# A change to a kernel

A Trainium2 kernel in Tile. Each change is traced through the code before it is run; then its result is given, and at the end why.

## The inputs

From the reference program:

~~~python
D_MODEL = 1024
BATCH = 1
SEQ = 512
DEPTH = 1
DEC_BATCH = 8
DEC_SEQ = 4
PAST_LEN = 4096
PAGE_SIZE = 128
D_CONV = D_MODEL
CONV_K = 31
D_RNN = 5 * D_MODEL // 4
RNN_HEADS = 16
RNN_HEAD_DIM = D_RNN // RNN_HEADS
RNN_CONV_K = 4
RG_C = 8.0
D_FF = 4 * D_MODEL
D_PLE = 256
LN_EPS = 1e-5
DN_ALPHA = (2.0 * DEPTH) ** 0.25
DN_BETA = (8.0 * DEPTH) ** -0.25
OFF_A_VAL = 0
OFF_A_GATE = OFF_A_VAL + D_CONV
OFF_B_X = OFF_A_GATE + D_CONV
OFF_B_GATE = OFF_B_X + D_RNN
OFF_G_A = OFF_B_GATE + D_RNN
OFF_G_B = OFF_G_A + D_MODEL
D_IN = OFF_G_B + D_MODEL
kernel_name = 'conformer_rglru_hybrid_step'
~~~

The reference program's inputs, by name, type and shape:

~~~text
x_prompt: float32 [1, 512, 1024]
x_sample: float32 [8, 4, 1024]
state_conv_a: float32 [1, 8, 30, 1024]
state_conv_b: float32 [1, 8, 3, 1280]
state_h: float32 [1, 8, 1280]
p_prompt: float32 [1, 1, 512, 256]
p_sample: float32 [1, 8, 4, 256]
w_in: float32 [1, 1024, 6656]
w_dw_a: float32 [1, 31, 1024]
b_dw_a: float32 [1, 1024]
ln_a_g: float32 [1, 1024]
ln_a_b: float32 [1, 1024]
w_proj_a: float32 [1, 1024, 1024]
w_dw_b: float32 [1, 4, 1280]
b_dw_b: float32 [1, 1280]
w_rg_a: float32 [1, 16, 80, 80]
b_rg_a: float32 [1, 16, 80]
w_rg_x: float32 [1, 16, 80, 80]
b_rg_x: float32 [1, 16, 80]
rg_lam: float32 [1, 1280]
w_proj_b: float32 [1, 1280, 1024]
w_out: float32 [1, 1024, 1024]
ln1_g: float32 [1, 1024]
ln1_b: float32 [1, 1024]
w_ff1: float32 [1, 1024, 4096]
w_ff2: float32 [1, 4096, 1024]
w_ple_gate: float32 [1, 1024, 1024]
w_ple_proj: float32 [1, 256, 1024]
ln2_g: float32 [1, 1024]
ln2_b: float32 [1, 1024]
~~~

## The kernel

This version passes the check below.

~~~python
from collections import deque
from contextlib import ExitStack
import concourse.bass as bass
import concourse.tile as tile
from concourse import mybir
from concourse.masks import make_identity
from concourse._compat import with_exitstack
F32 = mybir.dt.float32
F32R = mybir.dt.float32r
AF = mybir.ActivationFunctionType
OP = mybir.AluOpType
AX = mybir.AxisListType
P = 128
SEQ, NB, NS = 512, 8, 4
T = SEQ + NB * NS
D, DR, DFF, DPLE = 1024, 1280, 4096, 256
HEADS, HD = 16, 80
CK, RK = 31, 4
EPS = 1e-5
ALPHA = 2.0 ** 0.25
PB = 256
HALVES = ((256, 288), (0, 256))
SLOTS = 71
RAW_BUFS = 3
SPLIT_BUFS = 4
LOAD_AHEAD = 4
HI_AHEAD = 3
LO_AHEAD = 2
LEAD = 2.0
CONV_DUE = 7
CB_DUE = 1
LNA_DUE = 2
RG0_DUE = 8
RG_PRIO = (1.5, 2.0)
ROOTS_AFTER = (0, 1)
ORDER = "a0 a1 a2 x0 x1 x2 a3 r0 g0 g1 g2 x3 x4 b0 b1 r1 g3 g4 b2 b3 c0 c1 c2 c3 p0 p1 p2 p3 q0 q1 q2 q3"
_PAR_A = ("b_dw_a", "ln_a_g", "ln_a_b", "ln1_g", "ln1_b")
_PAR_R = ("w_dw_b", "b_dw_b", "b_rg_a", "b_rg_x", "rg_lam", "state_h")
SPAN = (32, 112, 32, 112, 32)
RG_MOVES = (((1, 0, 80, 48),),
            ((0, 0, 0, 32), (2, 0, 112, 16)),
            ((1, 48, 0, 64), (3, 0, 64, 64)),
            ((2, 16, 0, 16), (4, 0, 96, 32)),
            ((3, 64, 0, 48),))
RG_COLS = (0, 896, 1280)
INF = float("inf")
def tname(x):
    return x.tensor.name
def width(ap):
    n = 1
    for d in ap.shape[1:]:
        n *= d
    return n
class Clocks:
    STEP = 0.13
    SETS = {AF.Sigmoid: 1, AF.Exp: 2, AF.Tanh: 2, AF.Sqrt: 3, AF.Gelu_apprx_tanh: 4}
    def __init__(self):
        self.t = dict.fromkeys("TVSGD", 0.0)
        self.ready, self.used, self.rings = {}, {}, {}
        self.set = None
        self.dma = 0.0
        self.end = 0.0
    def ring(self, tag, tile_, bufs):
        r = self.rings.setdefault(tag, [])
        if len(r) >= bufs:
            self.used[tname(tile_)] = self.used.get(r[-bufs], 0.0) + self.STEP
        r.append(tname(tile_))
    def cost(self, e, name, out, args, kw):
        n = width(out)
        if e == "T":
            return 0.23 if name == "transpose" else n / 2400.0
        if e == "V":
            if name == "tensor_reduce":
                n = width(args[0])
            rate = {"reciprocal": 6.4, "tensor_copy": 0.55, "tensor_scalar": 0.5, "memset": 0.02}.get(name, 1.04)
            return (0.02 if name == "memset" else 0.08) + n * rate / 1000.0
        if e == "S":
            t = 0.085 + 0.85 * n / 1000.0 + 0.095 * sum(hasattr(kw.get(k), "tensor") for k in ("bias", "scale"))
            new = self.SETS.get(args[1])
            if new and new != self.set:
                self.set = new
                t += 1.3
            return t
        return 0.11 + n * (2.2 if name in ("tensor_mul", "tensor_add") else 1.0) / 1000.0
    def op(self, e, name, out, args, kw):
        ins = [a for a in list(args) + list(kw.values()) if hasattr(a, "tensor")]
        o = tname(out)
        start = max([self.t[e], self.used.get(o, 0.0) if e != "T" or kw.get("start") or name == "transpose" else 0.0]
                    + [self.ready.get(tname(a), 0.0) for a in ins])
        if e == "D":
            self.t["D"] = start + 0.47
            self.dma = max(self.dma, start + 1.1) + width(out) * out.shape[0] * 4 / 360e3
            end = self.dma + 0.9
        else:
            end = self.t[e] = start + self.cost(e, name, out, args, kw)
        self.ready[o] = end + self.STEP
        for a in ins + [out]:
            self.used[tname(a)] = max(self.used.get(tname(a), 0.0), end)
        self.end = max(self.end, end)
class Engine:
    def __init__(self, clocks, key, eng):
        self.clocks, self.key, self.eng = clocks, key, eng
    def __getattr__(self, name):
        fn = getattr(self.eng, name)
        def call(out, *args, **kw):
            self.clocks.op(self.key, name, out, args, kw)
            return fn(out, *args, **kw)
        return call
@with_exitstack
def tile_hybrid_step(ctx: ExitStack, tc: tile.TileContext, I, O):
    nc = tc.nc
    ctx.enter_context(tc.manual_schedule())
    cpool = ctx.enter_context(tc.tile_pool(name="const", bufs=1))
    apool = ctx.enter_context(tc.tile_pool(name="act", bufs=SLOTS))
    wpool = ctx.enter_context(tc.tile_pool(name="wts", bufs=1))
    ppool = ctx.enter_context(tc.tile_pool(name="psum", bufs=1, space=bass.MemoryType.PSUM))
    def act(name, dt=F32):
        return apool.tile([P, T], dt, tag="act", name=name)
    def mm_psum(name):
        ps = ppool.tile([P, 1024], F32, tag="mm", name=name, bufs=3)
        clocks.ring("mm", ps, 3)
        return ps
    def misc_psum(name):
        ps = ppool.tile([P, 512], F32, tag="misc", name=name, bufs=2)
        clocks.ring("misc", ps, 2)
        return ps
    def tok(ps):
        return ps[:, PB:PB + T]
    def tokh(ps, h):
        o, n = HALVES[h]
        return ps[:, PB + o:PB + o + n]
    def cols(t, h):
        o, n = HALVES[h]
        return t[:, o:o + n]
    clocks = Clocks()
    TE, V, S, G, DMA = (Engine(clocks, k, e) for k, e in
                        zip("TVSGD", (nc.tensor, nc.vector, nc.scalar, nc.gpsimd, nc.sync)))
    ident = cpool.tile([P, P], F32, name="ident")
    make_identity(nc, ident)
    ones = cpool.tile([P, P], F32R, name="ones")
    eps_t = cpool.tile([P, 1], F32, name="eps_t")
    G.memset(eps_t, EPS)
    ones_f = cpool.tile([P, P], F32, name="ones_f")
    G.memset(ones_f, 1.0 / D)
    S.activation(ones, ones_f, AF.Copy)
    specs = []
    def w_spec(w, row0, nk, col0, ncol):
        src = w[row0:row0 + nk * P, col0:col0 + ncol].rearrange("(k p) m -> p k m", p=P)
        def load(raw):
            DMA.dma_start(raw[:, :nk * ncol].rearrange("p (k m) -> p k m", k=nk), src)
        specs.append((load, nk * ncol))
    def rg_spec(g, gate_, part):
        src = I["w_rg"][g, gate_, :, RG_COLS[part]:RG_COLS[part + 1]]
        n = RG_COLS[part + 1] - RG_COLS[part]
        if part:
            stacked.add(len(specs))
        specs.append((lambda raw: DMA.dma_start(raw[:, :n], src), n))
    raws, his, splits, held, fast, stacked = {}, {}, {}, set(), set(), set()
    state = {"next": 0, "loaded": 0, "hi": 0, "lo": 0, "done": 0}
    def load_raw():
        j = state["loaded"]
        raws[j] = wpool.tile([P, 1024], F32, tag="raw", name=f"raw{j}", bufs=RAW_BUFS)
        clocks.ring("raw", raws[j], RAW_BUFS)
        specs[j][0](raws[j])
        state["loaded"] += 1
    def parts(j, tag):
        if j in held:
            return [act(f"{tag}{j}_{i}", F32R)[:, :512] for i in range(2)]
        t = wpool.tile([P, 1024], F32R, tag=tag, name=f"{tag}{j}", bufs=SPLIT_BUFS)
        clocks.ring(tag, t, SPLIT_BUFS)
        return [t[:, :specs[j][1]]]
    def pieces(j, ts):
        w = specs[j][1] // len(ts)
        return [(t, raws[j][:, i * w:i * w + w]) for i, t in enumerate(ts)]
    def split_hi():
        j = state["hi"]
        his[j] = parts(j, "hi")
        for t, raw in pieces(j, his[j]):
            S.activation(t, raw, AF.Copy)
        state["hi"] += 1
    def split_lo():
        j = state["lo"]
        if j in stacked:
            hi = his.pop(j)
            rows = slice(64, 96)
            V.tensor_sub(hi[0][rows], raws[j][rows, :specs[j][1]], hi[0][rows].bitcast(F32))
            raws.pop(j)
            splits[j] = (hi, None)
            state["lo"] += 1
            return
        lo, hi = parts(j, "lo"), his.pop(j)
        for (t, raw), th_ in zip(pieces(j, lo), hi):
            V.tensor_sub(t, raw, th_.bitcast(F32))
        raws.pop(j)
        splits[j] = (hi, lo)
        state["lo"] += 1
    def in_buffers(j):
        return j - sum(1 for k in held if k < j)
    def may_split(j):
        return j in held or in_buffers(j) < in_buffers(state["done"]) + SPLIT_BUFS
    def stream(e, i):
        more = 2 if i in fast else 0
        if e == "D":
            j = state["loaded"]
            if j < len(specs) and j <= i + LOAD_AHEAD + more and j < state["lo"] + RAW_BUFS:
                return 0.0, load_raw
        if e == "S":
            j = state["hi"]
            if j < state["loaded"] and j <= i + HI_AHEAD + more and may_split(j):
                return clocks.ready[tname(raws[j])], split_hi
        if e == "V":
            j = state["lo"]
            if j < state["hi"] and j <= i + LO_AHEAD + more:
                return clocks.ready[tname(his[j][-1])], split_lo
        return None
    def next_chunk():
        i = state["next"]
        need(i)
        while state["lo"] <= i:
            for e in "DSV":
                it = stream(e, i)
                if it:
                    it[1]()
        state["next"] += 1
        fill()
        return splits.pop(i)
    def done(n=1):
        state["done"] += n
        fill()
    beside = []
    count = [0]
    class Seq:
        def __init__(self, prio, steps, due):
            self.prio, self.steps, self.due = prio, deque(steps), INF if due is None else due
            self.ready, self.last = 0.0, count[0]
        def when(self):
            r = self.ready
            for d in self.steps[0][2:]:
                r = max(r, d() if callable(d) else clocks.ready.get(tname(d), INF))
            return r
        def step(self):
            clocks.end = 0.0
            self.steps.popleft()[1]()
            count[0] += 1
            self.ready, self.last = clocks.end + clocks.STEP, count[0]
            if not self.steps:
                beside.remove(self)
    def put(prio, steps, due=None):
        count[0] += 1
        beside.append(Seq(prio, steps, due))
    def need(chunk):
        while True:
            q = [it for it in beside if it.due <= chunk]
            if not q:
                return
            it = min(q, key=lambda s_: (s_.when(), s_.prio, s_.last))
            assert it.when() < INF
            it.step()
    def fill():
        horizon = clocks.t["T"] + LEAD
        moved = True
        while moved:
            moved = False
            for e in "DSVGT":
                while clocks.t[e] < horizon:
                    now = clocks.t[e]
                    it = stream(e, state["next"] - 1)
                    if it and it[0] <= now:
                        it[1]()
                        moved = True
                        continue
                    best = None
                    for sq_ in beside:
                        if sq_.steps[0][0] == e:
                            w = sq_.when()
                            if w <= now:
                                k = (0, sq_.prio, sq_.last)
                            elif w < horizon and e != "T":
                                k = (1, w, sq_.prio)
                            else:
                                continue
                            if best is None or k < best[0]:
                                best = (k, sq_.step)
                    if it and it[0] < horizon and (best is None or (best[0][0] and it[0] <= best[0][1])):
                        best = (None, it[1])
                    if best is None:
                        break
                    best[1]()
                    moved = True
                    if e == "T":
                        break
    def mm(ps, w, c0, a, start, stop, halves=(0, 1), rows=P):
        passes = ((w[0], a[0]), (w[0], a[1]), (w[1], a[0])) if len(a) > 1 else ((w[0], a[0]),)
        for pi, (ww, aa) in enumerate(passes):
            c = c0 % 512 if len(ww) > 1 else c0
            for h in halves:
                TE.matmul(tokh(ps, h), ww[c0 // 512 if len(ww) > 1 else 0][:rows, c:c + P],
                                 cols(aa, h)[:rows], start=start and pi == 0, stop=stop and pi == len(passes) - 1)
    def plan(w, rows, col0, npair):
        for p in range(npair):
            for r in range(0, rows, 4 * P):
                w_spec(w, r, min(4, (rows - r) // P), col0 + 256 * p, 256)
    def pair(acts, mt0, evac, nkt=None):
        nkt = nkt or len(acts)
        pss = [mm_psum(f"ps{state['next']}_{j}") for j in range(2)]
        for k0 in range(0, nkt, 4):
            w = next_chunk()
            nk = min(4, nkt - k0)
            for j in range(2):
                for k in range(nk):
                    mm(pss[j], w, k * 256 + j * P, acts[k0 + k], k0 + k == 0, k0 + k == nkt - 1)
                    fill()
                if k0 + nk == nkt:
                    evac(mt0 + j, pss[j], None)
            state["done"] += 1
    def by_halves(acts, mt0, nmt, evac, between=None):
        nkt = len(acts)
        chunks = []
        nch = nkt // 4
        for h in range(2):
            for j in range(nmt):
                if h == 0 and j % 2 == 0:
                    for _ in range(nch):
                        chunks.append(next_chunk())
                ps = mm_psum(f"psq{state['next']}_{h}_{j}")
                for k in range(nkt):
                    mm(ps, chunks[(j // 2) * nch + k // 4], (k % 4) * 256 + (j % 2) * P, acts[k],
                       k == 0, k == nkt - 1, halves=(h,))
                    fill()
                evac(mt0 + j, ps, h)
                if h == 1 and j % 2:
                    done(nch)
                if between is not None:
                    between(h, j)
    def split_later(prio, src, name, done_, due, *deps):
        hi, lo = [], []
        def first():
            hi.append(act(name + "h", F32R))
            S.activation(hi[0], src, AF.Copy)
        def second():
            lo.append(act(name + "l", F32R))
            V.tensor_sub(lo[0], src, hi[0].bitcast(F32))
            done_((hi[0], lo[0]))
        put(prio, [("S", first) + deps, ("V", second)], due)
    def split_act(src, name, hi_eng=None, lo_eng=None):
        hi, lo = act(name + "h", F32R), act(name + "l", F32R)
        S.activation(hi, src, AF.Copy)
        (lo_eng or V).tensor_sub(lo, src, hi.bitcast(F32))
        return hi, lo
    w_in = I["w_in"][0]
    def plan_a(p):
        plan(w_in, D, 1024 + 256 * p, 1)
        plan(w_in, D, 256 * p, 1)
    def plan_rg(g):
        for gate_ in range(2):
            for part in range(2):
                rg_spec(g, gate_, part)
    PLANS = {"a": plan_a, "x": lambda p: plan(w_in, D, 2048 + 256 * p, 1), "g": lambda p: plan(w_in, D, 3328 + 256 * p, 1),
             "r": plan_rg, "b": lambda p: plan(w_in, D, 5632 + 256 * p, 1),
             "c": lambda p: plan(w_in, D, 4608 + 256 * p, 1),
             "p": lambda p: plan(I["w_proj_b"][0], DR, 256 * p, 1),
             "q": lambda p: plan(I["w_proj_a"][0], D, 256 * p, 1)}
    AT = {}
    for step in ORDER.split():
        AT[step] = len(specs)
        PLANS[step[0]](int(step[1]))
    RG_AT, PROJ_B, PROJ_A = (AT["r0"], AT["r1"]), AT["p0"], AT["q0"]
    OUT_AT = len(specs)
    plan(I["w_out"][0], D, 0, 4)
    held.update(range(OUT_AT + 4, OUT_AT + 10))
    fast.update(range(OUT_AT + 2, OUT_AT + 16))
    for j in range(2):
        w_spec(I["w_ple_proj"][0], 0, 2, 512 * j, 512)
    held.update(range(len(specs) + 4, len(specs) + 8))
    plan(I["w_ple_gate"][0], D, 0, 4)
    ff_order = [(1, 0), (1, 1), (2, 0), (1, 2), (2, 1), (1, 3), (2, 2), (2, 3)]
    for kind, q in ff_order:
        if kind == 1:
            plan(I["w_ff1"][0], D, 1024 * q, 4)
        else:
            for p in range(4):
                for r in range(2):
                    w_spec(I["w_ff2"][0], 1024 * q + 512 * r, 4, 256 * p, 256)
    held.update(range(len(specs) - 4, len(specs)))
    x = []
    x_raw = {}
    def load_x(cts):
        for ct in cts:
            x_raw[ct] = act(f"xr{ct}")
            DMA.dma_start(x_raw[ct], I["x"][P * ct:P * ct + P])
    def split_x(cts):
        for ct in cts:
            x.append(split_act(x_raw.pop(ct), f"x{ct}"))
    load_x([0])
    load_raw()
    load_x(range(1, 4))
    load_raw()
    load_x(range(4, 8))
    load_raw()
    split_hi()
    split_x([0])
    split_lo()
    split_x(range(1, 4))
    split_hi()
    split_lo()
    split_x(range(4, 8))
    names_a = _PAR_A
    NA = CK + len(names_a)
    par_a = cpool.tile([P, NA, 8], F32, name="par_a")
    ctx_a = [apool.tile([P, 2, NB, CK - 1 + NS], F32, tag="act", name=f"ctx_a{j}") for j in range(4)]
    R_OFF = {"w_dw_b": 24, "b_dw_b": 28, "b_rg_a": 29, "b_rg_x": 30, "rg_lam": 31, "state_h": 32}
    NR_ = 40
    par_r = cpool.tile([P, NR_, 10], F32, name="par_r")
    ctx_b = cpool.tile([P, 10, NB, RK - 1 + NS], F32, name="ctx_b")
    c2 = cpool.tile([P, 10], F32, name="c2")
    nc4 = cpool.tile([P, 10], F32, name="nc4")
    hl = cpool.tile([P, 10, 1 + NB], F32, name="hl")
    def A(name, ct):
        j = CK + names_a.index(name)
        return par_a[:, j, ct:ct + 1]
    def R(name, ct, k=0):
        j = R_OFF[name] + k
        return par_r[:, j, ct:ct + 1]
    stage = {}
    def load_params():
        for t, n in ((par_a, "par_a"), (par_r, "par_r")):
            DMA.dma_start(t, I[n])
    def load_states():
        for j in range(4):
            stage[j] = act(f"sst{j}")
            DMA.dma_start(stage[j][:, :2 * NB * (CK - 1)].rearrange("p (c r) -> p c r", c=2),
                              I["state_a"][:, 2 * j:2 * j + 2])
    def place_states():
        G.tensor_copy(ctx_b[:, :, :, 0:RK - 1], par_r[:, 0:24, :].rearrange("p (b r) c -> p c b r", r=RK - 1))
        for j in range(4):
            S.activation(ctx_a[j][:, :, :, 0:CK - 1],
                         stage[j][:, :2 * NB * (CK - 1)].rearrange("p (c b r) -> p c b r", c=2, r=CK - 1), AF.Copy)
    def param_math():
        lam = par_r[:, R_OFF["rg_lam"], :]
        def small(n):
            return cpool.tile([P, 10], F32, name=n)
        nl, al, e, d, z, z2, s = (small(n) for n in ("nl", "al", "e", "d", "z", "z2", "s"))
        V.tensor_scalar(nl, lam, -1.0, None, op0=OP.mult)
        V.tensor_max(al, lam, nl)
        S.activation(e, al, AF.Exp, scale=-1.0)
        V.tensor_scalar(d, e, 2.0, None, op0=OP.add)
        V.reciprocal(d, d)
        V.tensor_mul(z, e, d)
        V.tensor_mul(z2, z, z)
        V.tensor_scalar(s, z2, 1.0 / 19.0, 1.0 / 17.0, op0=OP.mult, op1=OP.add)
        for k in (15, 13, 11, 9, 7, 5, 3, 1):
            V.tensor_mul(s, s, z2)
            V.tensor_scalar(s, s, 1.0 / k, None, op0=OP.add)
        V.tensor_mul(s, s, z)
        V.tensor_scalar(nl, nl, 0.0, None, op0=OP.max)
        V.scalar_tensor_tensor(s, s, 2.0, nl, op0=OP.mult, op1=OP.add)
        V.tensor_scalar(c2, s, 4.0, None, op0=OP.mult)
        V.tensor_scalar(nc4, s, -8.0, None, op0=OP.mult)
    class Norm:
        def __init__(self, name, tiles, total):
            self.n, self.t, self.total = name, tiles, total
            self.mu, self.rs = {}, {}
            self.v = None
            self.s2 = None
            self.sq = {}
        def prep_hi(self, src, h):
            if self.s2 is None:
                self.s2 = (act(self.n + "sh", F32R), act(self.n + "sl", F32R))
            S.activation(cols(self.s2[0], h), cols(src, h), AF.Copy)
        def prep_lo(self, src, h):
            V.tensor_sub(cols(self.s2[1], h), cols(src, h), cols(self.s2[0], h).bitcast(F32))
        def mean_prep(self, h):
            self.prep_hi(self.total, h)
            self.prep_lo(self.total, h)
        def _mm(self, pair_, h, nm):
            ps = misc_psum(self.n + nm + str(h))
            o, n = HALVES[h]
            for i in range(2):
                TE.matmul(ps[:, :n], ones, cols(pair_[i], h), start=i == 0, stop=i == 1)
            return ps[:, :n]
        def mean_mm(self, h):
            self.mu[h] = self._mm(self.s2, h, "mu")
        def center(self, h, ct):
            if self.v is None:
                self.v = act(self.n + "v")
            d = cols(self.t[ct], h)
            V.tensor_sub(d, d, self.mu[h])
            if ct == 0:
                S.activation(cols(self.v, h), d, AF.Square)
            else:
                if (ct, "sq") not in self.sq:
                    self.sq[ct, "sq"] = act(f"{self.n}sq{ct}")
                S.activation(cols(self.sq[ct, "sq"], h), d, AF.Square)
        def add_sq(self, h, ct):
            if ct:
                V.tensor_add(cols(self.v, h), cols(self.v, h), cols(self.sq[ct, "sq"], h))
        def var_prep(self, h):
            self.prep_hi(self.v, h)
            self.prep_lo(self.v, h)
        def var_mm(self, h):
            ps = self._mm(self.s2, h, "va")
            S.activation(cols(self.v, h), ps, AF.Sqrt, bias=eps_t)
            V.reciprocal(cols(self.v, h), cols(self.v, h))
        def norm(self, h, ct, eng=None):
            d = cols(self.t[ct], h)
            (eng or V).tensor_mul(d, d, cols(self.v, h))
    sg, u, ca = [None] * 8, [None] * 8, [None] * 8
    sum_a = [None]
    out_a = {}
    todo = []
    def evac_gate_a(mt, ps, h):
        sg[mt] = act(f"sg{mt}")
        S.activation(sg[mt], tok(ps), AF.Sigmoid)
    def evac_val_a(mt, ps, h):
        u[mt] = act(f"u{mt}")
        V.tensor_mul(u[mt], tok(ps), sg[mt])
        sg[mt] = None
        G.tensor_copy(st_u[:, mt, :], u[mt][:, SEQ - (CK - 1):SEQ])
        G.tensor_copy(ctx_a[mt // 2][:, mt % 2, :, CK - 1:], u[mt][:, SEQ:].rearrange("p (b t) -> p b t", t=NS))
        todo.append(mt)
        if mt > 1:
            while todo:
                queue_conv_a(todo.pop(0))
    def queue_conv_a(ct):
        def wk(k):
            return par_a[:, k, ct:ct + 1]
        prod = {}
        def products():
            for t in range(NS):
                if t % 2 == 0:
                    prod[t // 2] = apool.tile([P, NB, 2, CK], F32, tag="act", name=f"prod{ct}_{t}")
                G.tensor_mul(prod[t // 2][:, :, t % 2, :], ctx_a[ct // 2][:, ct % 2, :, t:t + CK],
                             par_a[:, 0:CK, ct].unsqueeze(1).to_broadcast([P, NB, CK]))
        def reduce(t):
            cv = conv_s[:, ct, :].rearrange("p (b t) -> p b t", t=NS)
            V.tensor_reduce(cv[:, :, 2 * t:2 * t + 2], prod[t], op=OP.add, axis=AX.X)
        def first():
            ca[ct] = act(f"ca{ct}")
            S.activation(ca[ct][:, :SEQ], u[ct][:, :SEQ], AF.Identity, scale=wk(CK - 1), bias=A("b_dw_a", ct))
            S.activation(ca[ct][:, SEQ:], conv_s[:, ct, :], AF.Identity, bias=A("b_dw_a", ct))
        def tap(k):
            s = CK - 1 - k
            V.scalar_tensor_tensor(ca[ct][:, s:SEQ], u[ct][:, :SEQ - s], wk(k), ca[ct][:, s:SEQ],
                                   op0=OP.mult, op1=OP.add)
        def last():
            if sum_a[0] is None:
                sum_a[0] = act("sum_a")
                G.tensor_copy(sum_a[0], ca[ct])
            else:
                G.tensor_add(sum_a[0], sum_a[0], ca[ct])
        turn = lambda: 0.0 if len(summed) >= ct // 2 * 2 - 1 else INF
        steps = [("G", products, turn), ("V", lambda: reduce(0)), ("V", lambda: reduce(1)), ("S", first)]
        steps += [("V", lambda k=k: tap(k)) for k in range(CK - 1)]
        put(3 + 0.1 * (ct // 2), steps + [("G", last)] + [("V", lambda: summed.append(ct))],
            PROJ_A - CONV_DUE)
    summed = []
    conv_s = cpool.tile([P, 8, NB * NS], F32, name="conv_s")
    st_u = cpool.tile([P, 8, CK - 1], F32, name="st_u")
    def store_a():
        DMA.dma_start(O[2], st_u)
        for j in range(4):
            DMA.dma_start(O[5][:, 2 * j:2 * j + 2], ctx_a[j])
    load_params()
    load_raw()
    load_states()
    load_raw()
    def run_a(p):
        pair(x, 2 * p, evac_gate_a)
        pair(x, 2 * p, evac_val_a)
        if p == 0:
            place_states()
            param_math()
            while todo:
                queue_conv_a(todo.pop(0))
        if p == 3:
            put(5, [("D", store_a, st_u, *ctx_a)])
    bx, cb, cbs, gate, hb = [None] * 10, [None] * 10, [None] * 10, [None] * 10, [None] * 10
    def evac_bx(mt, ps, h):
        bx[mt] = act(f"bx{mt}")
        S.activation(bx[mt], tok(ps), AF.Copy)
        G.tensor_copy(ctx_b[:, mt, :, RK - 1:], bx[mt][:, SEQ:].rearrange("p (b t) -> p b t", t=NS))
        G.tensor_copy(tb[:, mt, :], bx[mt][:, SEQ - 3:SEQ])
        conv_b(mt)
        if mt % 2:
            conv_b_sample(mt - 1)
            for ct in (mt - 1, mt):
                put(1 + 0.01 * ct, [("V", lambda k=k, ct=ct: conv_tap_b(ct, k)) for k in range(RK - 1)]
                    + [("S", lambda ct=ct: split_hi_cb(ct), cb[ct]), ("V", lambda ct=ct: split_lo_cb(ct)),
                       ("D", lambda ct=ct: move_rows(ct))], RG_AT[ct // 5] - CB_DUE)
    spans = {}
    def move_rows(ct):
        b0 = ct // 5 * 5
        for m, d, r, n in RG_MOVES[ct - b0]:
            k = b0 + m
            if k not in spans:
                spans[k] = tuple(act(f"span{k}_{i}", F32R) for i in range(1 if SPAN[m] == 32 else 2))
            to = [(0, 0), (1, 0)] if len(spans[k]) > 1 else [(0, 0), (0, 32), (0, 64)]
            for i, (t, o) in enumerate(to):
                DMA.dma_start(spans[k][t][o + d:o + d + n].bitcast(F32), cbs[ct][i % 2][r:r + n].bitcast(F32))
    def split_hi_cb(ct):
        cbs[ct] = (act(f"cb{ct}h", F32R), act(f"cb{ct}l", F32R))
        S.activation(cbs[ct][0], cb[ct], AF.Copy)
    def split_lo_cb(ct):
        V.tensor_sub(cbs[ct][1], cb[ct], cbs[ct][0].bitcast(F32))
    def conv_tap_b(ct, k):
        s = RK - 1 - k
        V.scalar_tensor_tensor(cb[ct][:, s:SEQ], bx[ct][:, :SEQ - s], par_r[:, R_OFF["w_dw_b"] + k, ct:ct + 1], cb[ct][:, s:SEQ],
                               op0=OP.mult, op1=OP.add)
    def conv_b(ct):
        cb[ct] = act(f"cb{ct}")
        S.activation(cb[ct][:, :SEQ], bx[ct][:, :SEQ], AF.Identity, scale=R("w_dw_b", ct, RK - 1),
                     bias=R("b_dw_b", ct))
    def conv_b_sample(c0):
        ws = R_OFF["w_dw_b"]
        acc_, t = (cpool.tile([P, 2, NB, NS], F32, tag=f"cbs{i}", name=f"cbs{i}_{c0}", bufs=1) for i in range(2))
        for k in range(RK):
            w = par_r[:, ws + k, c0:c0 + 2].unsqueeze(2).unsqueeze(3).to_broadcast([P, 2, NB, NS])
            G.tensor_mul(t if k else acc_, ctx_b[:, c0:c0 + 2, :, k:k + NS], w)
            if k:
                G.tensor_add(acc_, acc_, t)
        for j in range(2):
            G.tensor_scalar(cb[c0 + j][:, SEQ:].rearrange("p (b t) -> p b t", t=NS), acc_[:, j], R("b_dw_b", c0 + j),
                            None, op0=OP.add)
    tb = cpool.tile([P, 10, RK - 1], F32, name="tb")
    def store_b():
        DMA.dma_start(O[3], tb)
        DMA.dma_start(O[6], ctx_b)
    def evac_bgate(mt, ps, h):
        gate[mt] = act(f"gate{mt}")
        S.activation(gate[mt], tok(ps), AF.Gelu_apprx_tanh)
    th, sq, aa, gg = ([None] * 10 for _ in range(4))
    def rg_group(g):
        b0 = 5 * g
        def prod(mt, w, isx):
            ps = mm_psum(f"rg{g}_{mt}_{isx}")
            ct = b0 + mt
            mm(ps, w[0], P * mt, cbs[ct], True, False)
            if mt % 2:
                mm(ps, w[0], 640 + P * (mt // 2), spans[ct], False, True, rows=112)
            else:
                mm(ps, w[1], P * (mt // 2), spans[ct], False, True, rows=96)
            if not isx:
                th[ct] = act(f"th{ct}")
                S.activation(th[ct], tok(ps), AF.Sigmoid, bias=R("b_rg_a", ct))
            else:
                gg[ct] = act(f"gg{ct}")
                S.activation(gg[ct], tok(ps), AF.Sigmoid, bias=R("b_rg_x", ct))
                G.tensor_mul(gg[ct], gg[ct], cb[ct])
            fill()
        def decay_act(mt):
            ct = b0 + mt
            aa[ct] = act(f"aa{ct}")
            S.activation(aa[ct], th[ct], AF.Exp, scale=nc4[:, ct:ct + 1])
            S.activation(th[ct], th[ct], AF.Tanh, scale=c2[:, ct:ct + 1])
        def roots(mt):
            ct = b0 + mt
            sq[ct] = th[ct]
            S.activation(sq[ct], th[ct], AF.Sqrt)
        def scan(mt):
            ct = b0 + mt
            t8 = cpool.tile([P, NB], F32, tag="t8", name=f"t8_{ct}", bufs=2)
            a0 = aa[ct][:, SEQ::NS]
            def last():
                V.tensor_tensor_scan(sq[ct], aa[ct], gg[ct], 0.0, op0=OP.mult, op1=OP.add)
                G.tensor_copy(hl[:, ct, :], sq[ct][:, SEQ - 1::NS])
                G.tensor_mul(gate[ct], gate[ct], sq[ct])
            def part(p):
                if p == 0:
                    hb[ct] = (act(f"hb{ct}h", F32R), act(f"hb{ct}l", F32R))
                    S.activation(hb[ct][0], gate[ct], AF.Copy)
                else:
                    V.tensor_sub(hb[ct][1], gate[ct], hb[ct][0].bitcast(F32))
            fns = [
                lambda: V.scalar_tensor_tensor(sq[ct], aa[ct], -2.0, sq[ct], op0=OP.add, op1=OP.mult),
                lambda: V.memset(sq[ct][:, 0:1], -1.0),
                lambda: V.tensor_scalar(aa[ct], aa[ct], -1.0, 1.0, op0=OP.mult, op1=OP.add),
                lambda: V.scalar_tensor_tensor(gg[ct], gg[ct], -1.0, sq[ct], op0=OP.mult, op1=OP.mult),
                lambda: V.tensor_mul(t8, a0, par_r[:, R_OFF["state_h"]:R_OFF["state_h"] + NB, ct]),
                lambda: V.tensor_add(gg[ct][:, SEQ::NS], gg[ct][:, SEQ::NS], t8),
                lambda: V.memset(a0, 0.0),
                last]
            due = PROJ_B + ct // 4 if g else RG_AT[1] + RG0_DUE
            put(RG_PRIO[g] + 0.01 * ct, [("V", f, aa[ct], sq[ct], gg[ct]) for f in fns]
                + [("S", lambda: part(0)), ("V", lambda: part(1))], due)
        for isx in (1, 0):
            w = [next_chunk(), next_chunk()]
            for mt in range(5):
                prod(mt, w, isx)
                if mt > 2:
                    done()
        def all_decays():
            for mt in range(5):
                decay_act(mt)
        def all_roots():
            for mt in range(5):
                roots(mt)
            for mt in range(5):
                scan(mt)
        firsts = []
        def first(mt):
            ct = b0 + mt
            V.scalar_tensor_tensor(aa[ct], aa[ct], 1.0, th[ct], op0=OP.add, op1=OP.mult)
            firsts.append(clocks.end)
        def all_firsts():
            for mt in range(5):
                put(RG_PRIO[g], [("V", lambda mt=mt: first(mt))], PROJ_B - 1 if g else RG_AT[1] + RG0_DUE)
        put(RG_PRIO[g] - 0.1, [("S", all_decays, th[b0 + 4]), ("V", all_firsts),
                               ("S", all_roots, lambda: firsts[-1] + 0.13 if len(firsts) == 5 else INF)],
            PROJ_B - 1 if g else RG_AT[1] + RG0_DUE)
    def run_x(p):
        pair(x, 2 * p, evac_bx)
        if p == 4:
            put(5, [("D", store_b, tb, ctx_b)])
    lna = Norm("lna", ca, None)
    cas = [None] * 8
    def lna_out(ct):
        y, s = [], []
        def act_part():
            y.append(act(f"lay{ct}"))
            s.append(act(f"las{ct}"))
            S.activation(y[0], ca[ct], AF.Identity, scale=A("ln_a_g", ct), bias=A("ln_a_b", ct))
            S.activation(s[0], y[0], AF.Sigmoid)
            G.tensor_mul(y[0], y[0], s[0])
        def part(p):
            if p == 0:
                cas[ct] = (act(f"cas{ct}h", F32R), act(f"cas{ct}l", F32R))
                S.activation(cas[ct][0], y[0], AF.Copy)
            else:
                V.tensor_sub(cas[ct][1], y[0], cas[ct][0].bitcast(F32))
        put(0.3 + 0.01 * ct, [("V", lambda: V.tensor_mul(ca[ct], ca[ct], lna.v)), ("S", act_part),
                              ("S", lambda: part(0)), ("V", lambda: part(1))], PROJ_A + ct // 4)
    def lna_steps():
        def start():
            lna.total = sum_a[0]
        def prep(f, h):
            return [("S", lambda: lna.prep_hi(f(), h)), ("V", lambda: lna.prep_lo(f(), h))]
        steps = [("V", start, lambda: 0.0 if len(summed) == 8 else INF)]
        for h in range(2):
            steps += prep(lambda: lna.total, h)
        steps += [("T", lambda: lna.mean_mm(0)), ("T", lambda: lna.mean_mm(1))]
        seq_ = [(h, ct) for ct in range(8) for h in range(2)]
        for i, (h, ct) in enumerate(seq_):
            steps.append(("V", lambda h=h, ct=ct: lna.center(h, ct)))
            if i > 1:
                steps.append(("V", lambda i=i: lna.add_sq(*seq_[i - 2])))
        steps += [("V", lambda: lna.add_sq(0, 7)), ("V", lambda: lna.add_sq(1, 7))]
        for h in range(2):
            steps += prep(lambda: lna.v, h)
        steps += [("T", lambda: lna.var_mm(0)), ("T", lambda: lna.var_mm(1))]
        put(0.2, steps + [("V", lambda: [lna_out(ct) for ct in range(8)])], PROJ_A - LNA_DUE)
    lna_steps()
    sb = [None] * 8
    def evac_gb(mt, ps, h):
        sb[mt] = act(f"sb{mt}")
        S.activation(sb[mt], tok(ps), AF.Sigmoid)
    def evac_projb(mt, ps, h):
        V.tensor_mul(sb[mt], tok(ps), sb[mt])
    def run_p(p):
        pair(hb, 2 * p, evac_projb, nkt=10)
        if p == 3:
            DMA.dma_start(O[4], hl)
    sa = [None] * 8
    def evac_ga(mt, ps, h):
        sa[mt] = act(f"sa{mt}")
        S.activation(sa[mt], tok(ps), AF.Sigmoid)
    mix = [None] * 8
    p_raw = []
    def load_rest():
        load_x(range(8))
        for t in range(2):
            p_raw.append(act(f"pr{t}"))
            DMA.dma_start(p_raw[t], I["p"][P * t:P * t + P])
    def evac_proja(mt, ps, h):
        V.tensor_mul(sa[mt], tok(ps), sa[mt])
        (G if mt < 6 else V).tensor_add(sa[mt], sa[mt], sb[mt])
        def keep(parts_):
            mix[mt] = parts_
        split_later(0.4 + 0.01 * mt, sa[mt], f"mix{mt}", keep, OUT_AT + mt // 4, sa[mt])
    def run_q(p):
        pair(cas, 2 * p, evac_proja, nkt=8)
        if p == 0:
            load_rest()
    runs = {"a": run_a, "x": run_x, "g": lambda p: pair(x, 2 * p, evac_bgate), "r": rg_group,
            "b": lambda p: pair(x, 2 * p, evac_gb), "c": lambda p: pair(x, 2 * p, evac_ga), "p": run_p,
            "q": run_q}
    for step in ORDER.split():
        runs[step[0]](int(step[1]))
    hb = cas = ca = None
    res = [None] * 8
    sum1 = act("sum1")
    def evac_out(mt, ps, h):
        if res[mt] is None:
            res[mt] = act(f"res{mt}")
        r, st = cols(res[mt], h), cols(sum1, h)
        V.scalar_tensor_tensor(r, cols(x_raw[mt], h), ALPHA, tokh(ps, h), op0=OP.mult, op1=OP.add)
        if mt == 0:
            G.tensor_copy(st, r)
        else:
            V.tensor_add(st, st, r)
    pin = []
    ln1 = Norm("ln1", res, sum1)
    x1 = [(act(f"x1h{c}", F32R), act(f"x1l{c}", F32R)) for c in range(8)]
    def center(n, h, cts):
        for ct in cts:
            n.center(h, ct)
            if ct:
                n.add_sq(h, ct - 1)
        if cts[-1] == 7:
            n.add_sq(h, 7)
    def finish1(h, cts, lo_cts):
        for ct in cts:
            ln1.norm(h, ct)
            r = cols(res[ct], h)
            S.activation(r, r, AF.Identity, scale=A("ln1_g", ct), bias=A("ln1_b", ct))
            S.activation(cols(x1[ct][0], h), r, AF.Copy)
        for ct in lo_cts:
            V.tensor_sub(cols(x1[ct][1], h), cols(res[ct], h), cols(x1[ct][0], h).bitcast(F32))
    def between1(h, j):
        if h == 0 and j in (3, 5):
            t = j // 2 - 1
            pin.append(split_act(p_raw[t], f"p{t}"))
        if h == 0 and j == 7:
            ln1.mean_prep(0)
        if h == 1:
            if j == 0:
                ln1.mean_mm(0)
            if j < 2:
                center(ln1, 0, ((0, 1, 2, 3), (4, 5, 6, 7))[j])
            if j == 1:
                ln1.var_prep(0)
            if j == 3:
                ln1.var_mm(0)
            if j > 2:
                finish1(0, range(2 * j - 6, min(8, 2 * j - 4)), range(max(0, 2 * j - 8), 2 * j - 6))
            if j == 7:
                ln1.mean_prep(1)
    by_halves(mix, 0, 8, evac_out, between1)
    pp = [None] * 8
    for j in range(2):
        w = next_chunk()
        for c in range(4):
            ps = mm_psum(f"pps{j}_{c}")
            for k in range(2):
                mm(ps, w, k * 512 + c * P, pin[k], k == 0, k == 1)
            i = 4 * j + c
            pp[i] = act(f"pp{i}")
            S.activation(pp[i], tok(ps), AF.Copy)
            if i == 1:
                ln1.mean_mm(1)
            if 1 <= i < 5:
                center(ln1, 1, (2 * i - 2, 2 * i - 1))
            if i == 4:
                ln1.var_prep(1)
            if i == 6:
                ln1.var_mm(1)
        done()
    acc = [act(f"acc{c}") for c in range(8)]
    def evac_ple(mt, ps, h):
        a = cols(acc[mt], h)
        S.activation(a, tokh(ps, h), AF.Sigmoid)
        V.tensor_mul(a, a, cols(pp[mt], h))
        V.scalar_tensor_tensor(a, cols(res[mt], h), ALPHA, a, op0=OP.mult, op1=OP.add)
    def between2(h, j):
        if h == 0 and j < 5:
            finish1(1, range(2 * j, min(8, 2 * j + 2)), range(max(0, 2 * j - 2), 2 * j))
    by_halves(x1, 0, 8, evac_ple, between2)
    res = pp = None
    hid = {}
    def evac_ff1(q):
        hid[q] = [None] * 8
        def f(mt, ps, h):
            t = act(f"ff{q}_{mt}")
            S.activation(t, tok(ps), AF.Relu)
            S.activation(t, t, AF.Square)
            hid[q][mt] = split_act(t, f"hid{q}_{mt}")
        return f
    def evac_ff2(mt, ps, h):
        a = acc[mt] if h is None else cols(acc[mt], h)
        V.tensor_add(a, a, tok(ps) if h is None else tokh(ps, h))
    yp = O[0]
    ys = O[1]
    rows = {}
    stats = {}
    def turn(ps, t, cts, c0):
        nr = P if t < 4 else 32
        for ct in cts:
            TE.transpose(ps[:nr, c0 + P * (ct % 4):c0 + P * (ct % 4) + P],
                                acc[ct][:, P * t:P * t + nr], ident)
        return ps[:nr, c0:c0 + 512]
    def span(ps, t, a, b):
        return ps[:P if t < 4 else 32, a:b]
    def row_stats(t, j, ps):
        nr = P if t < 4 else 32
        if t not in stats:
            stats[t] = (cpool.tile([P, 3, 6], F32, tag="bn", name=f"bn{t}", bufs=3),
                        cpool.tile([P, 2], F32, tag="mv", name=f"mv{t}", bufs=3))
        V.bn_stats(stats[t][0][:nr, j, :], ps)
    def row_scale(t, n):
        nr = P if t < 4 else 32
        bn, mv = stats[t]
        V.bn_aggr(mv[:nr], bn[:nr, 0:n])
        S.activation(mv[:nr, 1:2], mv[:nr, 1:2], AF.Sqrt, bias=eps_t[:nr])
        V.reciprocal(mv[:nr, 1:2], mv[:nr, 1:2])
    def row_out(t, j, ps, beside_vector=False):
        nr = P if t < 4 else 32
        mean, scale = stats[t][1][:nr, 0:1], stats[t][1][:nr, 1:2]
        c = slice(512 * j, 512 * j + 512)
        g, b = rows["g"][:nr, c], rows["b"][:nr, c]
        y = act(f"y{t}_{j}")[:nr, :512]
        if beside_vector:
            shift = cpool.tile([P, 1], F32, name=f"shift{t}")
            V.scalar_tensor_tensor(shift[:nr], mean, -1.0, scale, op0=OP.mult, op1=OP.mult)
            S.activation(y, ps, AF.Identity, scale=scale, bias=shift[:nr])
            G.tensor_mul(y, y, g)
            G.tensor_add(y, y, b)
        else:
            V.scalar_tensor_tensor(y, ps, mean, g, op0=OP.subtract, op1=OP.mult)
            V.scalar_tensor_tensor(y, y, scale, b, op0=OP.mult, op1=OP.add)
        DMA.dma_start((yp[P * t:P * t + P] if t < 4 else ys)[:, c], y)
    def tile_out(t):
        ps = mm_psum(f"yo{t}")
        parts = [turn(ps, t, range(4 * j, 4 * j + 4), 512 * j) for j in range(2)]
        for j in range(2):
            row_stats(t, j, parts[j])
        row_scale(t, 2)
        for j in range(2):
            row_out(t, j, parts[j])
    early = {}
    def between3(h, j):
        if h == 1 and j == 0:
            for nm in ("g", "b"):
                rows[nm] = wpool.tile([P, D], F32, tag="raw", name=f"rows_{nm}", bufs=RAW_BUFS)
                DMA.dma_start(rows[nm], I["ln2_" + nm].to_broadcast([P, D]))
        if h == 1 and j in (1, 3, 5):
            tile_out((4, 2, 3)[j // 2])
        if h == 1 and j == 4:
            for t in (0, 1):
                early[t] = turn(misc_psum(f"ye{t}"), t, range(4), 0)
                row_stats(t, 0, early[t])
    for kind, q in ff_order:
        if kind == 1:
            e = evac_ff1(q)
            for p in range(4):
                pair(x1, 2 * p, e)
        elif q < 3:
            for p in range(4):
                pair(hid[q], 2 * p, evac_ff2)
            hid[q] = None
        else:
            by_halves(hid[q], 0, 8, evac_ff2, between3)
    ps = mm_psum("yo01")
    for cts in (range(4, 7), range(7, 8)):
        for t in (0, 1):
            turn(ps, t, cts, 512 * t)
            row_stats(t, cts[0] // 3, span(ps, t, 512 * t + P * (cts[0] - 4), 512 * t + P * (cts[-1] - 3)))
    for t in (0, 1):
        row_scale(t, 3)
    row_out(0, 0, early[0], True)
    row_out(0, 1, span(ps, 0, 0, 512))
    row_out(1, 0, early[1])
    row_out(1, 1, span(ps, 1, 512, 1024))
_WEIGHTS = ("w_in", "w_proj_a", "w_proj_b", "w_out", "w_ff1", "w_ff2", "w_ple_gate",
            "w_ple_proj")
_OUTS = [(SEQ, D), (NB * NS, D), (P, 8, CK - 1), (P, 10, RK - 1), (P, 10, 1 + NB),
         (P, 8, NB, CK - 1 + NS), (P, 10, NB, RK - 1 + NS)]
def layout(inputs):
    import numpy as np
    n = {k: np.asarray(v) for k, v in inputs.items()}
    def per_channel(names, d):
        rows = np.concatenate([n[k].reshape(-1, d) for k in names])
        return rows.reshape(-1, d // P, P).transpose(2, 0, 1)
    out = {k: n[k] for k in _WEIGHTS}
    out["x"] = np.concatenate([n["x_prompt"].reshape(SEQ, D), n["x_sample"].reshape(-1, D)]).T
    out["p"] = np.concatenate([n["p_prompt"].reshape(SEQ, DPLE), n["p_sample"].reshape(-1, DPLE)]).T
    out["par_a"] = per_channel(("w_dw_a",) + _PAR_A, D)
    out["par_r"] = per_channel(("state_conv_b",) + _PAR_R, DR)
    out["state_a"] = n["state_conv_a"].reshape(NB * (CK - 1), 8, P).transpose(2, 1, 0)
    rg = out["w_rg"] = np.zeros((2, 2, P, RG_COLS[-1]), np.float32)
    for i, k in enumerate(("w_rg_x", "w_rg_a")):
        for g in range(2):
            w = np.zeros((640, 640), np.float32)
            for h in range(8):
                w[h * HD:h * HD + HD, h * HD:h * HD + HD] = n[k].reshape(HEADS, HD, HD)[g * 8 + h]
            for t in range(5):
                rg[g, i, :, P * t:P * t + P] = w[P * t:P * t + P, P * t:P * t + P]
                for m, d, r, rows in RG_MOVES[t]:
                    c = (640 if m % 2 else RG_COLS[1]) + P * (m // 2)
                    for o in (0,) if m % 2 else (0, 32, 64):
                        rg[g, i, o + d:o + d + rows, c:c + P] = w[P * t + r:P * t + r + rows, P * m:P * m + P]
    out["ln2_g"], out["ln2_b"] = n["ln2_g"], n["ln2_b"]
    return {k: np.ascontiguousarray(v) for k, v in out.items()}
def unlay(o):
    import numpy as np
    def rows(a, d):
        return np.ascontiguousarray(a.reshape(P, d // P, -1).transpose(2, 1, 0).reshape(-1, d))
    y, ys, ap, bp, h, as_, bs = o
    return (y.reshape(1, SEQ, D), ys.reshape(NB, NS, D), rows(ap, D)[None, None], rows(bp, DR)[None, None],
            rows(h[:, :, 0:1], DR)[None],
            rows(as_[..., NS:], D).reshape(1, NB, CK - 1, D), rows(bs[..., NS:], DR).reshape(1, NB, RK - 1, DR),
            rows(h[:, :, 1:], DR)[None])
def kernel(**inputs):
    import numpy as _np
    import concourse.bacc as _bacc
    from concourse.bass_utils import run_bass_kernel_spmd as _run
    nc = _bacc.Bacc("TRN2", target_bir_lowering=False, num_devices=1)
    arrays, ins = {}, {}
    for name, a in layout(inputs).items():
        arrays[f"in_{name}_dram"] = a
        ins[name] = nc.dram_tensor(f"in_{name}_dram", a.shape, F32, kind="ExternalInput").ap()
    outs = [nc.dram_tensor(f"out_{i}_dram", s, F32, kind="ExternalOutput").ap() for i, s in enumerate(_OUTS)]
    with tile.TileContext(nc) as tc:
        tile_hybrid_step(tc, ins, outs)
    r = _run(nc, [arrays], core_ids=[0])
    return unlay([_np.asarray(r.results[0][f"out_{i}_dram"]) for i in range(len(_OUTS))])
~~~

## The check

Each version is built for the chip and then run in the instruction-level simulator with its race detector on. The run must end, and the outputs must be finite and agree with the reference within bounds. A version can fail by a data race, a semaphore race, a deadlock, NaN or inf, wrong values, a read of memory that it has not written, or a refusal by the build. The simulator fills memory that was never written with NaN and refuses most reads of bytes that still belong to an earlier tile. Tile gives a tile its slot at its first write; tiles of one tag take their slots in the order in which the code first writes them, while other ready work may be reordered; a deadlock over slots is found when the kernel is built.

## Change 1, to the kernel above

~~~diff
--- before.py
+++ after.py
@@ -32,8 +32,8 @@
 LNA_DUE = 2
 RG0_DUE = 8
 RG_PRIO = (1.5, 2.0)
-ROOTS_AFTER = (0, 1)
-ORDER = "a0 a1 a2 x0 x1 x2 a3 r0 g0 g1 g2 x3 x4 b0 b1 r1 g3 g4 b2 b3 c0 c1 c2 c3 p0 p1 p2 p3 q0 q1 q2 q3"
+LN1_PRIO = 0.1
+ORDER = "a0 a1 a2 x0 x1 x2 a3 r0 g0 g1 g2 x3 x4 b0 b1 r1 g3 g4 b2 b3 c0 c1 c2 c3 p0 p1 p2 p3 s0 q0 q1 q2 q3"
 _PAR_A = ("b_dw_a", "ln_a_g", "ln_a_b", "ln1_g", "ln1_b")
 _PAR_R = ("w_dw_b", "b_dw_b", "b_rg_a", "b_rg_x", "rg_lam", "state_h")
 SPAN = (32, 112, 32, 112, 32)
@@ -318,6 +318,8 @@
         chunks = []
         nch = nkt // 4
         for h in range(2):
+            if h:
+                need(state["next"] - 0.5)
             for j in range(nmt):
                 if h == 0 and j % 2 == 0:
                     for _ in range(nch):
@@ -359,7 +361,8 @@
              "r": plan_rg, "b": lambda p: plan(w_in, D, 5632 + 256 * p, 1),
              "c": lambda p: plan(w_in, D, 4608 + 256 * p, 1),
              "p": lambda p: plan(I["w_proj_b"][0], DR, 256 * p, 1),
-             "q": lambda p: plan(I["w_proj_a"][0], D, 256 * p, 1)}
+             "q": lambda p: plan(I["w_proj_a"][0], D, 256 * p, 1),
+             "s": lambda p: w_spec(I["w_ple_proj"][0], 0, 2, 512 * p, 512)}
     AT = {}
     for step in ORDER.split():
         AT[step] = len(specs)
@@ -369,9 +372,11 @@
     plan(I["w_out"][0], D, 0, 4)
     held.update(range(OUT_AT + 4, OUT_AT + 10))
     fast.update(range(OUT_AT + 2, OUT_AT + 16))
-    for j in range(2):
-        w_spec(I["w_ple_proj"][0], 0, 2, 512 * j, 512)
-    held.update(range(len(specs) + 4, len(specs) + 8))
+    late_s = [p for p in range(2) if f"s{p}" not in AT]
+    for p in late_s:
+        PLANS["s"](p)
+    PLE_AT = len(specs)
+    held.update(range(PLE_AT + 4, PLE_AT + 8))
     plan(I["w_ple_gate"][0], D, 0, 4)
     ff_order = [(1, 0), (1, 1), (2, 0), (1, 2), (2, 1), (1, 3), (2, 2), (2, 3)]
     for kind, q in ff_order:
@@ -759,17 +764,34 @@
         pair(hb, 2 * p, evac_projb, nkt=10)
         if p == 3:
             DMA.dma_start(O[4], hl)
+        if p == 1:
+            load_p()
+            split_p()
     sa = [None] * 8
     def evac_ga(mt, ps, h):
         sa[mt] = act(f"sa{mt}")
         S.activation(sa[mt], tok(ps), AF.Sigmoid)
     mix = [None] * 8
     p_raw = []
-    def load_rest():
-        load_x(range(8))
+    pin, pp = [], [None] * 8
+    def load_p():
         for t in range(2):
             p_raw.append(act(f"pr{t}"))
             DMA.dma_start(p_raw[t], I["p"][P * t:P * t + P])
+    def split_p():
+        for t in range(2):
+            split_later(0.5, p_raw[t], f"p{t}", pin.append, AT.get("s0", OUT_AT + 8), p_raw[t])
+    def run_s(p):
+        w = next_chunk()
+        for c in range(4):
+            ps = mm_psum(f"pps{p}_{c}")
+            for k in range(2):
+                mm(ps, w, k * 512 + c * P, pin[k], k == 0, k == 1)
+            i = 4 * p + c
+            pp[i] = act(f"pp{i}")
+            S.activation(pp[i], tok(ps), AF.Copy)
+            fill()
+        done()
     def evac_proja(mt, ps, h):
         V.tensor_mul(sa[mt], tok(ps), sa[mt])
         (G if mt < 6 else V).tensor_add(sa[mt], sa[mt], sb[mt])
@@ -779,10 +801,10 @@
     def run_q(p):
         pair(cas, 2 * p, evac_proja, nkt=8)
         if p == 0:
-            load_rest()
+            load_x(range(8))
     runs = {"a": run_a, "x": run_x, "g": lambda p: pair(x, 2 * p, evac_bgate), "r": rg_group,
             "b": lambda p: pair(x, 2 * p, evac_gb), "c": lambda p: pair(x, 2 * p, evac_ga), "p": run_p,
-            "q": run_q}
+            "q": run_q, "s": run_s}
     for step in ORDER.split():
         runs[step[0]](int(step[1]))
     hb = cas = ca = None
@@ -797,73 +819,42 @@
             G.tensor_copy(st, r)
         else:
             V.tensor_add(st, st, r)
-    pin = []
     ln1 = Norm("ln1", res, sum1)
     x1 = [(act(f"x1h{c}", F32R), act(f"x1l{c}", F32R)) for c in range(8)]
-    def center(n, h, cts):
-        for ct in cts:
-            n.center(h, ct)
-            if ct:
-                n.add_sq(h, ct - 1)
-        if cts[-1] == 7:
-            n.add_sq(h, 7)
-    def finish1(h, cts, lo_cts):
-        for ct in cts:
-            ln1.norm(h, ct)
+    def norm1(h):
+        def affine(ct):
             r = cols(res[ct], h)
             S.activation(r, r, AF.Identity, scale=A("ln1_g", ct), bias=A("ln1_b", ct))
             S.activation(cols(x1[ct][0], h), r, AF.Copy)
-        for ct in lo_cts:
+        def low(ct):
             V.tensor_sub(cols(x1[ct][1], h), cols(res[ct], h), cols(x1[ct][0], h).bitcast(F32))
+        def tail():
+            for ct in range(8):
+                put(LN1_PRIO + 0.001 * ct, [("V", lambda ct=ct: ln1.norm(h, ct)), ("S", lambda ct=ct: affine(ct)),
+                                            ("V", lambda ct=ct: low(ct))], due)
+        due = PLE_AT + (7.5 if h else 0)
+        steps = [("S", lambda: ln1.prep_hi(sum1, h)), ("V", lambda: ln1.prep_lo(sum1, h)),
+                 ("T", lambda: ln1.mean_mm(h))]
+        for ct in range(8):
+            steps.append(("V", lambda ct=ct: ln1.center(h, ct)))
+            if ct > 1:
+                steps.append(("V", lambda ct=ct: ln1.add_sq(h, ct - 1)))
+        steps += [("V", lambda: ln1.add_sq(h, 7)), ("S", lambda: ln1.prep_hi(ln1.v, h)),
+                  ("V", lambda: ln1.prep_lo(ln1.v, h)), ("T", lambda: ln1.var_mm(h)), ("V", tail)]
+        put(LN1_PRIO, steps, due)
     def between1(h, j):
-        if h == 0 and j in (3, 5):
-            t = j // 2 - 1
-            pin.append(split_act(p_raw[t], f"p{t}"))
-        if h == 0 and j == 7:
-            ln1.mean_prep(0)
-        if h == 1:
-            if j == 0:
-                ln1.mean_mm(0)
-            if j < 2:
-                center(ln1, 0, ((0, 1, 2, 3), (4, 5, 6, 7))[j])
-            if j == 1:
-                ln1.var_prep(0)
-            if j == 3:
-                ln1.var_mm(0)
-            if j > 2:
-                finish1(0, range(2 * j - 6, min(8, 2 * j - 4)), range(max(0, 2 * j - 8), 2 * j - 6))
-            if j == 7:
-                ln1.mean_prep(1)
+        if j == 7:
+            norm1(h)
     by_halves(mix, 0, 8, evac_out, between1)
-    pp = [None] * 8
-    for j in range(2):
-        w = next_chunk()
-        for c in range(4):
-            ps = mm_psum(f"pps{j}_{c}")
-            for k in range(2):
-                mm(ps, w, k * 512 + c * P, pin[k], k == 0, k == 1)
-            i = 4 * j + c
-            pp[i] = act(f"pp{i}")
-            S.activation(pp[i], tok(ps), AF.Copy)
-            if i == 1:
-                ln1.mean_mm(1)
-            if 1 <= i < 5:
-                center(ln1, 1, (2 * i - 2, 2 * i - 1))
-            if i == 4:
-                ln1.var_prep(1)
-            if i == 6:
-                ln1.var_mm(1)
-        done()
+    for p in late_s:
+        run_s(p)
     acc = [act(f"acc{c}") for c in range(8)]
     def evac_ple(mt, ps, h):
         a = cols(acc[mt], h)
         S.activation(a, tokh(ps, h), AF.Sigmoid)
         V.tensor_mul(a, a, cols(pp[mt], h))
         V.scalar_tensor_tensor(a, cols(res[mt], h), ALPHA, a, op0=OP.mult, op1=OP.add)
-    def between2(h, j):
-        if h == 0 and j < 5:
-            finish1(1, range(2 * j, min(8, 2 * j + 2)), range(max(0, 2 * j - 2), 2 * j))
-    by_halves(x1, 0, 8, evac_ple, between2)
+    by_halves(x1, 0, 8, evac_ple)
     res = pp = None
     hid = {}
     def evac_ff1(q):
~~~

### Trace

1. The hunks, in order.
 - Constants: `ROOTS_AFTER` goes (nothing reads it), `LN1_PRIO` arrives, `ORDER` gains `s0` between `p3` and `q0`.
 - `by_halves`: `need(state["next"] - 0.5)` before the second half.
 - `PLANS["s"]`: w_ple_proj chunks. `late_s` and `PLE_AT` shift the `held` indices.
 - `run_p`: at p == 1, `load_p`/`split_p`, tag "act" (2 raw, 4 split tiles).
 - `run_s`: pps tiles of tag "mm", four pp tiles per call.
 - `run_q`: only `load_x`.
 - `norm1`: LN1 becomes queued steps, using tags "misc" and "act". `finish1`, `between2`, the old body of `between1` and the fixed pp loop go.

2. Chunk order against consumption. `AT["s0"]` is the spec just before `q0`, so `late_s` = [1]. `OUT_AT`..+7 is w_out, `OUT_AT+8` is s1, and `PLE_AT` = `OUT_AT+9`. `run_s(0)` takes one chunk after p3's three; `run_s(1)` takes `OUT_AT+8` after the out halves. Each `next_chunk` therefore meets its own spec. s0 is not held: its list has one tile and c0 = k*512 + c*128 ends at 1024. s1 is held: two tiles of 512, selected by `c0 // 512`. Both address correctly.

3. Split buffers. The PLE gate needs eight chunks alive at once. `held` covers `OUT_AT+4..9`, which now includes `PLE_AT`, and `PLE_AT+4..7`. That leaves `PLE_AT+1..3` in the ring of four. `may_split(PLE_AT+1)` compares against done = `OUT_AT+9`: difference 0 < 4; the last gives 2. `next_chunk` cannot spin.

4. Is `pin` complete and in order? `split_later` is due at `AT["s0"]`, and `run_s(0)` opens with `next_chunk`, whose `need` runs all due steps, so both entries exist. p0's DMA is modelled first, its S step has the earlier `when`, and ties go to the smaller `last`; its V step, which appends, precedes p1's. pp[0..3] come from s0 and pp[4..7] from s1, before `evac_ple`.

5. Shifted due points. `PROJ_A` is one spec later relative to p. Convolutions are due at `PROJ_A-7`, now p2's first chunk, and `lna` at p3's last. Both precede `q0`, and `lna_out` keeps due `PROJ_A + ct // 4`. In `need`, a step with `when` INF loses to the steps that unlock it. The assert holds.

6. LN1 order. Half 0 steps: prep, mean_mm, centers, adds, var, `tail`. Adds run 1..6 inside the loop (ct 2 to 7 adds ct-1) and 7 after it, so all seven squares enter v. `tail` puts eight sequences with the same due, and `need` re-reads `beside` each time round. Half 0 is due `PLE_AT`, forced by the first gate chunk. Half 1 is due `PLE_AT+7.5`; at the second half next = `PLE_AT+8`, so 7.5 <= 7.5 forces it. In the out halves the same call is `need(OUT_AT+7.5)`, which leaves half 0 of LN1 queued. Every x1 and res read follows its write.

7. Could the two halves mix? s2, v and sq are shared tiles, but columns are 256..543 and 0..255, disjoint. mean_mm and var_mm write "misc" tiles, separate banks from the "mm" group they may interrupt. The Trainium skill states that `first_mm` clears only the bank and quadrants it writes, so the interrupted sum survives. One bank holds 288 fp32. Center reads one PSUM operand on VectorE, which is legal.

8. Slots of "act", 71. During p2/p3: hb 20, sb 8, sa 8, ca 8, `lna`'s s2, v and sq up to 10, ctx_a 4, sum 1, pin 4 to 6: about 65. Later in `lna_out`: 36 + up to 24 + v 1 + 4 = 65. These fit.

9. End of out half 0: mix 16, x_raw 8, res 8, sum1 1, pin 4, pp 4, held 6 × 4 = 24, total 65. s2 makes 67; v and seven sq would make 75. Does this block for ever? x_raw frees one per `evac_out` of half 1. Each center step waits for its Square in the clock model, roughly 0.9 us, plus an add; a j takes 2.56 us. mean_mm falls late in j = 0. Approximate issue: center 0..2 before evac 0 (70, then 69), center 3, 4 before evac 1 (71, then 70), center 5, 6 before evac 2 (72).

10. At that overflow, sq6's Square waits on ScalarE. VectorE's next instructions are add 5, whose sq5 has a slot, and evac 2, which allocates nothing; evac 2 frees x_raw[2] and Square proceeds. add 6, the only dependent, comes after center 7. The same holds for sq7 with evac 3. ScalarE's split_hi of `OUT_AT+10`, `+11` is opened by done after j = 1 and issues ahead of those Squares, so no VectorE lo is trapped. It is a stall, with margin of about one center.

11. x1 tiles begin near j = 5, live about 70. PE's matmuls of j = 5 depend on no blocked tile: the "mm" ring has three, and j = 2 is evacuated. They free chunks 4 and 5, eight slots. j = 7 frees eight more. The earlier version already ran at this level: 71 at centering and 72 at j = 4, rescued by the same PE release, which agrees with `SLOTS = 71`.

12. PLE half 0: res 8, x1 16, pp 8, acc 8, held PLE chunks 5 × 4 = 20, s2 2, v 1, sq 7 = 70; pin, mix, x_raw and s1 are gone after `run_s(1)`, and sum1 after LN1's prep of half 1. It fits by one.

13. Forecast. No data order is broken; Tile derives waits from the accesses. The riskiest point is slot pressure in out half 1, where sq6 waits for a slot; evac 2 stands before add 6 on VectorE and closes it. That rests on estimated timing, so a slot deadlock is the residual risk. A pass is expected.

Verdict before the run: it passes the check (chance of passing: 77 in 100).

### Result

The version deadlocked.

~~~text
DeadlockException: Deadlock detected!
Tile raw94_5995 (needed by I-5996, InstDMACopy from kernel.py::107) is waiting for a slot of tag 'raw' of pool 'wts' (bufs=3); all of that tag's slots are held by raw91_5753, raw92_5769, raw93_5825.
Tile ln1sq6_5965 (needed by I-5966, InstActivation from kernel.py::107) is waiting for a slot of tag 'act' of pool 'act' (bufs=71); all of that tag's slots are held by hi85_0_5602, hi85_1_5603, hi86_0_5659, hi86_1_5660, hi87_0_5663, hi87_1_5664, hi88_0_5726, hi88_1_5727, hi89_0_5746, hi89_1_5747, hi90_0_5774, hi90_1_5775, ln1sh_5887, ln1sl_5888, ln1sq1_5916, ln1sq2_5919, ln1sq3_5926, ln1sq4_5942, ln1sq5_5955, ln1v_5912, lo85_0_5667, lo85_1_5668, lo86_0_5677, lo86_1_5678, lo87_0_5695, lo87_1_5696, lo88_0_5739, lo88_1_5740, lo89_0_5765, lo89_1_5766, lo90_0_5787, lo90_1_5788, mix0h_5166, mix0l_51 [cut]
Tile psq89_1_5_6070 (needed by I-6071, InstMatmult from kernel.py::107) is waiting for a slot of tag 'mm' of pool 'psum' (bufs=3); all of that tag's slots are held by psq89_1_2_5969, psq89_1_3_6008, psq89_1_4_6040.
If the tiles on a line above must be live at the same time, raise bufs= for their tag or give some of them another tag.
  line 1002, in kernel: with tile.TileContext(nc) as tc:
~~~

## Trying a fix

`ln1sq6` is the 72nd "act" tile (holder list cut): mix 16, `x_raw` 6 after two evacuations, res 8, sum1, pin 4, pp 4, held chunks 85..90 24, s2 2, v 1, sq1..5. Its Square blocks ScalarE until `evac_out` 2 frees `x_raw[2]`. `load_raw` of raw94 needs `state["lo"]` past 91; 5970..5994 cannot hold j = 2's 24 matmuls and that evacuation, so lo91 precedes it on VectorE. raw91 is still held, so VectorE has stopped there or earlier, likely behind hi91 or add 6. psq89_1_5 follows. Queuing centers through `steps.append(("V", lambda ct=ct: ln1.center(h, ct)))` set this off. A repair can supply slots: each square is added one center later, so two alternating tiles replace seven, with the queue kept.

~~~diff
--- before.py
+++ after.py
@@ -494,10 +494,10 @@
                 S.activation(cols(self.v, h), d, AF.Square)
             else:
-                if (ct, "sq") not in self.sq:
-                    self.sq[ct, "sq"] = act(f"{self.n}sq{ct}")
-                S.activation(cols(self.sq[ct, "sq"], h), d, AF.Square)
+                if ct % 2 not in self.sq:
+                    self.sq[ct % 2] = act(f"{self.n}sq{ct}")
+                S.activation(cols(self.sq[ct % 2], h), d, AF.Square)
         def add_sq(self, h, ct):
             if ct:
-                V.tensor_add(cols(self.v, h), cols(self.v, h), cols(self.sq[ct, "sq"], h))
+                V.tensor_add(cols(self.v, h), cols(self.v, h), cols(self.sq[ct % 2], h))
         def var_prep(self, h):
             self.prep_hi(self.v, h)
~~~

Before the first evacuation of out half 1 the total is 65 + 5 = 70, so no Square waits for a slot. In `lna` and `ln1` the add of square ct-2 precedes center ct, so reuse is ordered. If an x1 tile waits later, three free "mm" tiles let PE finish j = 5 and release eight chunk slots. PLE needs about 66. The remaining risk is a fault after this point that the deadlock hid; a pass is likely. Chance of passing: 85 in 100.

The patched version passed the check.

The run confirms that two alternating square tiles pass the check; it does not show which VectorE instruction stood first, and the patched version was not run on a chip. The queued centers did not set the fault off alone: without the four `pp` tiles that `s0` writes early, the total with s2, v and all seven squares comes to 71 and fits. The patch cures the fault and keeps the queue. It gives up separate tiles but adds no order within a half: the add of square ct-2 already precedes center ct on VectorE. `pin.append` still takes its order from modelled times; indexing would be firmer.

## Why change 1 failed

In this build the engines kept the order of emission, so a freeing instruction must not stand behind work that waits for the slot it frees, unless another release can supply one. The rule comes from `tc.manual_schedule()`, under which each engine issues its instructions in the order in which the kernel wrote them, together with Tile's fixed order of first writes. Before the change, `between1` called `center` after the group's `evac`, so evacuations 0 and 1 stood ahead of the last four centers and their adds.

On a chip. The build stops while the instructions are being ordered, so no program exists and nothing reaches a chip.

On a chip. The build stops while the instructions are being ordered, so no program exists and nothing reaches a chip.

The trace in hindsight. Step 9 counted the overflow correctly, and step 10 closed it wrongly, resting on two claims: that evac 2 comes ahead of add 6, which step 13 repeats as "evac 2 stands before add 6 on VectorE" and which held, and that "no VectorE lo is trapped", which did not. Both took emission order from estimated timing. `by_halves` shows that the `fill` calls in a group's matmul loop precede its `evac`, while `fill` runs ahead to `clocks.t["T"] + LEAD`. The two claims cannot both have held, and step 10's list of VectorE's next instructions, add 5 and then evac 2, was false in any case, since it left out `split_lo(91)`.

Step 11 leaned on "The earlier version already ran at this level: 71 at centering". Recounted, the earlier kernel held at most 69 there, because pp was not yet written and two evacuations had freed x_raw tiles before the last four centers. Its "j = 2 is evacuated" did not hold in the run either: psq89_1_5 waited while psq89_1_2 still held its slot. Step 13 named the slot risk but still expected a pass. The patched version removes the overflow of the squares itself, so its pass does not rest on step 10's timing.

To carry over. When fixed-place work becomes queued steps that a scheduler emits ahead, any step allocating from a nearly full tag must be checked against the in-order engine queue. If the instruction that frees the slot can be emitted behind something waiting on that allocation, a timing estimate does not close the question.
